# A change to a kernel

A Trainium2 kernel in Tile. Each change is traced through the code before it is run; then its result is given, and at the end why.

## The inputs

From the reference program:

~~~python
D_MODEL = 1024
BATCH = 1
SEQ = 2048
DEPTH = 1
DEC_BATCH = 1
DEC_SEQ = 64
PAST_LEN = 2048
CHUNK = 64
HEAD_DIM = 64
SSM_WIDTH = D_MODEL // 2
SSM_HEADS = SSM_WIDTH // HEAD_DIM
SSM_GROUPS = 2
D_STATE = 128
CONV_W = 4
CONV_DIM = SSM_WIDTH + 2 * SSM_GROUPS * D_STATE
ATTN_WIDTH = D_MODEL - SSM_WIDTH
ATTN_HEADS = ATTN_WIDTH // HEAD_DIM
KV_HEADS = 2
Q_PER_KV = ATTN_HEADS // KV_HEADS
WINDOW = 128
WIN_CHUNKS = WINDOW // CHUNK
D_FF = 256 * math.ceil(8 * D_MODEL / (3 * 256))
IN_COLS = SSM_WIDTH + CONV_DIM + SSM_HEADS + ATTN_WIDTH + 2 * KV_HEADS * HEAD_DIM
V_COL_START = IN_COLS - KV_HEADS * HEAD_DIM
LN_EPS = 1e-5
RMS_EPS = 1e-5
DEEPNORM_ALPHA = (2.0 * DEPTH) ** 0.25
DEEPNORM_BETA = (8.0 * DEPTH) ** -0.25
kernel_name = 'hymba_ssd_swa_sink_alibi_deepnorm_stream_step'
~~~

The reference program's inputs, by name, type and shape:

~~~text
x_prompt: float32 [1, 2048, 1024]
x_sample: float32 [1, 64, 1024]
state_conv: float32 [1, 1, 3, 1024]
state_ssm: float32 [1, 1, 8, 64, 128]
cache_k: float32 [1, 1, 128, 2, 64]
cache_v: float32 [1, 1, 128, 2, 64]
w_in: float32 [1, 1024, 2312]
conv_w: float32 [1, 4, 1024]
conv_b: float32 [1, 1024]
dt_bias: float32 [1, 8]
a_log: float32 [1, 8]
d_skip: float32 [1, 8]
ssm_norm_w: float32 [1, 512]
attn_sinks: float32 [1, 8]
w_out: float32 [1, 1024, 1024]
ln1_g: float32 [1, 1024]
ln1_b: float32 [1, 1024]
w_gate: float32 [1, 1024, 2816]
w_up: float32 [1, 1024, 2816]
w_down: float32 [1, 2816, 1024]
ln2_g: float32 [1, 1024]
ln2_b: float32 [1, 1024]
~~~

## The kernel

This version passes the check below. Parts that the changes do not touch are left out, as marked.

~~~python
import math
from contextlib import ExitStack
from itertools import zip_longest
import concourse.bass as bass
import concourse.tile as tile
from concourse import mybir
from concourse.bass_isa import ReduceOp
from concourse.masks import make_identity
from concourse._compat import with_exitstack
F16 = mybir.dt.float16
BF16 = mybir.dt.bfloat16
F32 = mybir.dt.float32
U32 = mybir.dt.uint32
I32 = mybir.dt.int32
AF = mybir.ActivationFunctionType
ALU = mybir.AluOpType
AX = mybir.AxisListType
PSUM = bass.MemoryType.PSUM
DRAM = bass.MemoryType.DRAM
P = 128
D = 1024
KC = D // P
SEQ = 2048
DSEQ = 64
BLK = 256
NB = SEQ // BLK
DFF = 2816
NF = DFF // P
NP_ = NF // 2
NH = 8
XB = 8
HI = {}
LO = {}
AT = (4,6,7,8)
ALPHA = 2.0 ** 0.25
LN_EPS = 1e-5
RMS_EPS = 1e-5
COL_X, COL_B, COL_C, COL_DT, COL_Q, COL_K = 512, 1024, 1280, 1536, 1544, 2056
VO = 128
DTO = 256
KVW = 264
BK, BV, BQ, BX, BB, BC, BZ = 8, 8, 4, 2, 6, 7, 0
TP = 1.0 / 3.0
@with_exitstack
def layer_kernel(ctx: ExitStack, tc: tile.TileContext, I, O, consts):
    nc = tc.nc
    V, S, G, T, Q = nc.vector, nc.scalar, nc.gpsimd, nc.tensor, nc.sync
    cp = ctx.enter_context(tc.tile_pool(name="cp", bufs=1))
    small = ctx.enter_context(tc.tile_pool(name="small", bufs=4))
    es_w = ExitStack()
    ap_ = es_w.enter_context(tc.tile_pool(name="apool", bufs=9, side="right"))
    dp = ctx.enter_context(tc.tile_pool(name="dp", bufs=1, space=DRAM))
    psm = ctx.enter_context(tc.tile_pool(name="psm", bufs=2, space=PSUM))
    xp = I["x_prompt"].rearrange("b l d -> (b l) d")
    xs = I["x_sample"].rearrange("b l d -> (b l) d")
    def pool(name, stack, **kw):
        return stack.enter_context(tc.tile_pool(name=name, reuse_waits="tile", **kw))
    def bc_ap(ap1d, n):
        return bass.AP(tensor=ap1d.tensor, offset=ap1d.offset, ap=[[0, P], [1, n]])
    def scale_from(amax, inv, s, top=2.0 ** 13, tag="", ps=None):
        pm = small.tile([P, 1], F32, tag="pm" + tag, name="pm")
        if ps is None:
            G.partition_all_reduce(pm, amax, P, ReduceOp.absmax)
        else:
            T.matmul(ps, amax.to_broadcast([P, P]), ident, start=True, stop=True)
            V.tensor_reduce(out=pm, in_=ps, op=ALU.max, axis=AX.X)
        scale_bits(pm, inv, s, top, tag)
    def max3():
        return psx[0].tile([P, P], F32, tag="max", name="pmx")
    psx = []
    def scale_bits(pm, inv, s, top=2.0 ** 13, tag=""):
        pb = small.tile([P, 1], F32, tag="pb" + tag, name="pb")
        V.tensor_scalar(out=pb.bitcast(U32), in0=pm.bitcast(U32), scalar1=0x7F000000, scalar2=0x7F000000,
                        op0=ALU.bitwise_and, op1=ALU.bitwise_xor)
        V.tensor_scalar(out=s, in0=pb, scalar1=2.0 ** 60, scalar2=top, op0=ALU.min, op1=ALU.mult)
        V.reciprocal(inv, s)
    def absmax(out, in_):
        ax = {2: AX.X, 3: AX.XY, 4: AX.XYZ}[len(in_.shape)]
        V.tensor_reduce(out=out, in_=in_, op=ALU.max, axis=ax, apply_absolute_value=True)
    def rsqrt(v, y, n, L=P, tag="rsw"):
        w = small.tile([P, 4], F32, tag=tag, name="rsw")[:L, :n]
        V.tensor_scalar(out=y.bitcast(I32), in0=v.bitcast(I32), scalar1=1, scalar2=None,
                        op0=ALU.arith_shift_right)
        V.tensor_scalar(out=y.bitcast(I32), in0=y.bitcast(I32), scalar1=-1, scalar2=0x5F3759DF,
                        op0=ALU.mult, op1=ALU.add)
        for _ in range(3):
            V.tensor_tensor(out=w, in0=y, in1=y, op=ALU.mult)
            V.scalar_tensor_tensor(out=w, in0=w, scalar=-0.5, in1=v, op0=ALU.mult, op1=ALU.mult)
            V.scalar_tensor_tensor(out=y, in0=w, scalar=1.5, in1=y, op0=ALU.add, op1=ALU.mult)
    def rsqrt1(v, eps, y, L=P):
        w = small.tile([P, 1], F32, tag="rsw1", name="rsw1")[:L]
        V.tensor_scalar(out=v, in0=v, scalar1=eps, scalar2=0.5, op0=ALU.add, op1=ALU.mult)
        V.tensor_scalar(out=y.bitcast(I32), in0=v.bitcast(I32), scalar1=1, scalar2=None,
                        op0=ALU.arith_shift_right)
        V.tensor_scalar(out=y.bitcast(I32), in0=y.bitcast(I32), scalar1=-1, scalar2=0x5EF759DF - 2 ** 31,
                        op0=ALU.mult, op1=ALU.add)
        for _ in range(3):
            V.scalar_tensor_tensor(out=w, in0=y, scalar=v, in1=y, op0=ALU.mult, op1=ALU.mult)
            V.scalar_tensor_tensor(out=y, in0=w, scalar=-1.5, in1=y, op0=ALU.add, op1=ALU.mult)
    def mm3(out, lh, ll, rh, rl, start=True, stop=True, resume=False):
        kw = {"skip_group_check": True} if resume else {}
        T.matmul(out, lh, rh, start=start, stop=False, **kw)
        T.matmul(out, lh, rl, start=False, stop=False, **kw)
        T.matmul(out, ll, rh, start=False, stop=stop, **kw)
    es_a, es_e = ExitStack(), ExitStack()
    ea = pool("ea", es_a, bufs=1, side="right")
    def load_x(src, r0, n, b):
        L = min(n, P)
        ts_ = []
        for t in range((n + P - 1) // P):
            if n < P:
                xt = [ea.tile([P, 512], F32, tag="tmp", bufs=4, name=f"x{b}_{t}_{kk}") for kk in range(2)]
                for kk in range(2):
                    Q.dma_start(out=xt[kk][:L], in_=src[r0:r0 + L, kk * 512:kk * 512 + 512])
            else:
                x_ = ea.tile([P, D], F32, tag="x", bufs=2, name=f"x{b}_{t}")
# ... lines 117 to 120 left out
    def scale_x(ts_, n, ps=None):
        L = min(n, P)
        am = small.tile([P, 2], F32, tag="xam", name="xam")
# ... lines 124 to 130 left out
        am1 = small.tile([P, 1], F32, tag="am", name="am1")
        V.tensor_tensor(out=am1, in0=am[:, 0:1], in1=am[:, 1:2], op=ALU.max)
        xinv = small.tile([P, 2], F32, tag="xinv", name="xinv")
        scale_from(am1, xinv[:, 0:1], xinv[:, 1:2], tag="x", ps=ps)
        return ts_, xinv
    def split_x(ts_, xinv, n, b, parts=False, ps=None):
        L = min(n, P)
        w = min(n, BLK)
        xs_ = [[ea.tile([P, 4, w], F16, tag=f"xh{w}", bufs=XB if w == BLK else 4, name=f"x{b}_{hl}_{kk}")
                for kk in range(2)] for hl in range(2)]
        def part(t, kk):
                xt = ts_[t]
                pt = (ps or psm).tile([P, 4, P], F32, tag="sm" if ps else "mm", name="ptx")
                for k in range(4):
                    T.transpose(pt[:, k, :L], xt[kk][:L, k * P:k * P + P], ident[:L, :L])
                h = xs_[0][kk][:, :, t * P:t * P + L]
                lo = xs_[1][kk][:, :, t * P:t * P + L]
                S.activation(h, pt[:, :, :L], AF.Identity, scale=xinv[:, 1:2])
                V.scalar_tensor_tensor(out=lo, in0=pt[:, :, :L], scalar=xinv[:, 1:2], in1=h,
                                       op0=ALU.mult, op1=ALU.subtract)
# ... lines 151 to 158 left out
    def fetch_w(i, rawp):
        raw = rawp.tile([P, KC, KVW], F32, tag="raw", name=f"raw{i}")
# ... lines 161 to 181 left out
    ident = cp.tile([P, P], F32, name="ident")
    make_identity(nc, ident)
    invw = cp.tile([P, 9], F32, name="invw")
    wsc = cp.tile([P, 9], F32, name="wsc")
    ones = cp.tile([P, 1], F32, name="ones")
    G.memset(ones, 1.0)
    nd = [dp.tile([P, 2, D], F32, name=f"nd{b}", tag=f"nd{b}") for b in range(NB + 1)]
    hd = [[dp.tile([P, 2, 4, P], F16, name=f"hd{b}_{i}", tag=f"hd{b}_{i}") for i in range(8)] for b in range(NB)]
    hds = dp.tile([P, 2, 2, 4, DSEQ], F16, name="hds", tag="hds")
    wsd = [[[dp.tile([P, 2, 4, P], F16, name=f"ws{p}_{m}_{i}", tag=f"ws{p}_{m}_{i}") for i in range(8)]
            for m in range(2)] for p in range(NP_)]
    mix = [dp.tile([P, 2, 2, 2, 4, P] if b < NB else [P, 2, 1, 2, 4, DSEQ], F16, name=f"mix{b}", tag=f"mix{b}")
# ... lines 194 to 198 left out
    def load_w(i, raw):
        w = 256 if i < 8 else KVW
        am = small.tile([P, 1], F32, tag="am", name="am")
        wt = ap_.tile([P, 2, KC, KVW], F16, tag="A", name=f"w{i}")
# ... lines 203 to 219 left out
    ixs = [cp.tile([P, 9], F32, name=f"ix{i}") for i in range(2)]
    xh0 = [split_x(*x_first[0], DSEQ, NB, ps=pss)]
    def first_w(i, raw):
        wA[i] = load_w(i, raw)
        if i == 8:
            xh0.append(split_x(*x_first[1], BLK, 0, ps=pss))
        for j in range(2):
            V.tensor_tensor(out=ixs[j][:, i:i + 1], in0=invw[:, i:i + 1], in1=x_first[j][1][:, 0:1], op=ALU.mult)
    first_w(8, raw8)
    first_w(6, raw6)
    vc = e1.tile([P, P], F32, tag="v", bufs=5, name="vc")
    Q.dma_start(out=vc, in_=I["cache_v"].rearrange("o b t g d -> (o b t) (g d)"))
    vmc = small.tile([P, 1], F32, tag="vmx", bufs=8, name="vmc")
    absmax(vmc, vc)
    ss = ea.tile([P, 4, P], F32, tag="tmp", bufs=4, name="ss")
    Q.dma_start(out=ss, in_=I["state_ssm"].rearrange("o b (j h) p n -> (o b h p) j n", h=2))
    first_w(7, fetch_w(7, rawp))
    triu = e1.tile([P, P], F32, name="triu")
    Q.dma_start(out=triu, in_=consts["triu"])
    abias = e1.tile([P, 4, 192], F32, name="abias")
    sel = cp.tile([P, NH], BF16, name="sel")
# ... lines 241 to 244 left out
    par = cp.tile([P, 84], F32, name="par")
    dts_b = cp.tile([P, NH], F32, name="dtb")
    a_neg = cp.tile([P, NH], F32, name="a_neg")
    dcol = cp.tile([P, 4], F32, name="dcol")
    sink = cp.tile([P, 4], F32, name="sink")
    invm = cp.tile([P, 9], F32, name="invm")
    hsc = cp.tile([P, 2], F32, name="hsc")
    eps = cp.tile([P, 1], F32, name="eps")
    G.memset(eps, 1.0)
    CW = lambda i, c: par[:, i * 8 + c:i * 8 + c + 1]
    CB = lambda c: par[:, 32 + c:33 + c]
    NW = lambda c: par[:, 40 + c:41 + c]
    G1 = par[:, 44:52]
    B1 = par[:, 52:60]
    with tc.tile_pool(name="ld", bufs=1) as ld:
        rows = ld.tile([P, P], F32, name="rows")
# ... lines 261 to 266 left out
        pp = psc.tile([P, P], F32, tag="at", name="pp")
# ... lines 268 to 270 left out
        hv = ld.tile([P, 4, NH], F32, name="hv")
# ... lines 272 to 281 left out
        gm = ld.tile([P, 2], F32, name="gm")
        absmax(gm[:, 0:1], G1)
        absmax(gm[:, 1:2], B1)
        gm2 = ld.tile([P, 2], F32, name="gm2")
        G.partition_all_reduce(gm2, gm, P, ReduceOp.absmax)
        hb = ld.tile([P, 1], F32, name="hb")
# ... lines 288 to 292 left out
    if True:
        def proj_pair(i, xh, n, cols=(0, 1)):
            w = wA[i]
            ps = psm.tile([P, 2, 256], F32, tag="mm", name=f"mm{i}")
            for c in cols:
                for k in range(KC):
                    mm3(ps[:, c, :n], w[:, 0, k, c * P:c * P + P], w[:, 1, k, c * P:c * P + P],
                        xh(0, k, 0, n), xh(1, k, 0, n), start=(k == 0), stop=(k == KC - 1))
            return ps
        def softplus_da(dtr, n, dt, dA):
            sh = [P, 2, NH]
            na = small.tile(sh, F32, tag="sp1", name="na")[:, :n]
            V.scalar_tensor_tensor(out=na, in0=dtr, scalar=-1.0, in1=dtr, op0=ALU.mult, op1=ALU.min)
            u = small.tile(sh, F32, tag="sp2", name="u")[:, :n]
            S.activation(u, na, AF.Exp)
            r = small.tile(sh, F32, tag="sp3", name="r")[:, :n]
            V.tensor_scalar(out=r, in0=u, scalar1=2.0, scalar2=None, op0=ALU.add)
            V.reciprocal(r, r)
            s_ = small.tile(sh, F32, tag="sp4", name="s_")[:, :n]
            V.tensor_tensor(out=s_, in0=u, in1=r, op=ALU.mult)
            t = small.tile(sh, F32, tag="sp5", name="t")[:, :n]
            V.tensor_tensor(out=t, in0=s_, in1=s_, op=ALU.mult)
            q = small.tile(sh, F32, tag="sp6", name="q")[:, :n]
# ... lines 316 to 321 left out
        def in_proj(b, st, xh, ixw):
            sample = b == NB
            n = DSEQ if sample else BLK
            L = min(n, P)
# ... lines 326 to 329 left out
            kT = e1.tile([P, P + BLK], F32, tag="kT", bufs=2, name=f"kT{b}")
            if not sample and b > 0:
                G.tensor_copy(kT[:, :P], st["prev"]["kT"][:, BLK:BLK + P])
            if sample:
                kc_ = e1.tile([P, P], F32, tag="v", bufs=5, name="kc_")
                Q.dma_start(out=kc_[:, :P], in_=I["cache_k"].rearrange("o b t g d -> (o b t) (g d)"))
                pk = psc.tile([P, 512], F32, tag="at", name="pk")
# ... lines 337 to 339 left out
            psv = psm.tile([P, 512], F32, tag="mm", name="psv").rearrange("p (t c) -> p t c", t=2)
# ... lines 341 to 344 left out
            dtr = small.tile([P, 2, NH], F32, tag="dtr", name="dtr")
            for t in range(nt):
# ... lines 347 to 350 left out
                v = e1.tile([P, P], F32, tag="v", bufs=5, name=f"v{b}_{t}")
# ... lines 352 to 355 left out
                vmx = small.tile([P, 1], F32, tag="vmx", bufs=8, name="vmx")
# ... lines 357 to 360 left out
            dt = small.tile([P, 2, NH], F32, tag="dt", name="dt")
            dA = small.tile([P, 2, NH], F32, tag="dA", name="dA")
# ... lines 363 to 366 left out
            bm_ = small.tile([P, 1], F32, tag="bm", name="bm")
# ... lines 368 to 371 left out
            msc = small.tile([P, 1], F32, tag="msc", name="msc")
            if sample or b == 0:
                scale_from(bm_, invm[:, b:b + 1], msc, tag="m")
            xT = e1.tile([P, 4, BLK], F32, tag="xT", bufs=2, name=f"xT{b}")
            bcT = e1.tile([P, 4, BLK], F32, tag="bcT", bufs=2, name=f"bcT{b}")
            hist = small.tile([P, 3, 8], F32, tag="hist", bufs=3, name=f"hist{b}")
            for i, (wi, dst, c2) in enumerate(((6, bcT, 0), (7, bcT, 2), (2, xT, 0), (3, xT, 2))):
# ... lines 379 to 381 left out
                cin = ea.tile([P, 2, BLK + 3], F32, tag="cin", bufs=4, name=f"cin{b}_{i}")
# ... lines 383 to 385 left out
                cc = ea.tile([P, 2, BLK], F32, tag="tmp", bufs=4, name="cc")[:, :, :n]
# ... lines 387 to 391 left out
                th = ea.tile([P, 2, BLK], F32, tag="tmp", bufs=4, name="th")[:, :, :n]
# ... lines 393 to 395 left out
            zs = e1.tile([P, 4, BLK], F32, tag="zs", bufs=2, name=f"zs{b}")
            for i in range(2):
                yield
                ps = proj_pair(i, xh, n)
                zt = ea.tile([P, 2, BLK], F32, tag="tmp", bufs=4, name="zt")[:, :, :n]
                th = ea.tile([P, 2, BLK], F32, tag="tmp", bufs=4, name="zth")[:, :, :n]
# ... lines 402 to 406 left out
            for i in range(2):
                yield
                ps = proj_pair(4 + i, xh, n)
                q = e1.tile([P, 4, 2, 64], F32, tag="q", bufs=4, name=f"q{b}_{i}")
# ... lines 411 to 415 left out
        def mixers(st, Sst):
            b, n = st["b"], st["n"]
            L, nt = st["L"], st["nt"]
            for t in range(nt):
                my = eb.tile([P, 2, 4, L], F16, tag="my", bufs=4, name=f"my{b}_{t}")
                late = (st["bm"], b) if t == 0 and not st["sample"] and b else None
                Sst = ssd_tile(t, L, st["xT"], st["bcT"], st["zs"], st["dt"], st["dA"], Sst, my, st["msc"], late)
                Q.dma_start(out=mix[b][:, 0, t], in_=my)
            for t in range(nt):
                mo = eb.tile([P, 2, 4, L], F16, tag="mo", bufs=3, name=f"mo{b}_{t}")
# ... lines 426 to 429 left out
        def softplus_da_L(dtr, dt, dA, L):
            G.memset(dtr[:, 1], 0.0)
            G.memset(dtr[64:, 0], 0.0)
            softplus_da(dtr, 2, dt, dA)
        def ssd_tile(t, L, xT, bcT, zs, dt, dA, Sst, my, msc, late):
            tok = slice(t * P, t * P + L)
            dAt, dtt = dA[:L, t], dt[:L, t]
            pB = pss.tile([P, 512], F32, tag="sm", name="pB")
# ... lines 438 to 440 left out
            d3 = eb.tile([P, P], F32, tag="d3", bufs=1, name="d3")
# ... lines 442 to 445 left out
            c3 = eb.tile([P, P], BF16, tag="c3", bufs=1, name="c3")[:, :L]
# ... lines 447 to 450 left out
            cs = small.tile([P, NH], F32, tag="cs", name="cs")
            V.tensor_copy(cs[:L], pB[:L, 256:264])
            btok = eb.tile([P, 256], F32, tag="bt", bufs=1, name="btok")
            S.activation(btok[:L], pB[:L, :256], AF.Copy)
            te = small.tile([P, 2, NH], F32, tag="te", name="te")
            if L < P:
                G.memset(te[:, 0], 0.0)
            ex = eb.tile([P, 4, P], F32, tag="ex", bufs=1, name="ex")
            pcb = pss.tile([P, 2, 256], F32, tag="sm", name="pcb")
# ... lines 460 to 463 left out
            cbm = eb.tile([P, 2, P], F32, tag="cbm", bufs=1, name="cbm")
# ... lines 465 to 467 left out
            for g in range(2):
                cum = pss.tile([P, 4, P], F32, tag="sm", name="cum")
# ... lines 470 to 475 left out
                seg = eb.tile([P, 4, P], F32, tag="seg", bufs=3, name="seg")
# ... lines 477 to 489 left out
            px = pss.tile([P, 512], F32, tag="sm", name="px")
            for j in range(4):
                T.transpose(px[:L, j * P:j * P + P], xT[:, j, tok], ident)
            xdt = eb.tile([P, NH, 64], F32, tag="xdt", bufs=1, name="xdt")
            V.tensor_tensor(out=xdt[:L], in0=px[:L].rearrange("p (h d) -> p h d", d=64),
                            in1=dtt.unsqueeze(2).to_broadcast([L, NH, 64]), op=ALU.mult)
            xw = eb.tile([P, NH, 64], F32, tag="xw", bufs=1, name="xw")
            G.tensor_tensor(out=xw[:L], in0=xdt[:L], in1=te[:L, 0].unsqueeze(2).to_broadcast([L, NH, 64]),
                            op=ALU.mult)
            po = pss.tile([P, 4, P], F32, tag="sm", name="po")
            for j in range(4):
                T.matmul(po[:, j, :L], Sst[:, j * P:j * P + P], bcT[:, 2 + j // 2, tok], start=True, stop=True)
            y = eb.tile([P, 4, P], F32, tag="tmpb", bufs=4, name="y")
            V.tensor_tensor(out=y[:, :, :L], in0=po[:, :, :L], in1=ex[:, :, :L], op=ALU.mult)
            pd = pss.tile([P, 4, P], F32, tag="sm", name="pd")
# ... lines 505 to 511 left out
            pS = pss.tile([P, 512], F32, tag="sm", name="pS")
# ... lines 513 to 515 left out
            Sn = e1.tile([P, 512], F32, tag="S", bufs=2, name="Sn")
# ... lines 517 to 520 left out
            sq = eb.tile([P, 4, P], F32, tag="tmpb", bufs=4, name="sq")
            S.activation(sq[:, :, :L], y[:, :, :L], AF.Square)
            pn = pss.tile([P, 512], F32, tag="sm", name="pn")
# ... lines 524 to 527 left out
            vv = small.tile([P, 2], F32, tag="vv", name="vv")
            V.tensor_scalar(out=vv[:L], in0=pn[:L, 256:258], scalar1=1.0 / 256.0, scalar2=RMS_EPS,
                            op0=ALU.mult, op1=ALU.add)
            rs = small.tile([P, 2], F32, tag="rs", name="rs")
            rsqrt(vv[:L], rs[:L], 2, L)
            V.tensor_scalar(out=rs[:L], in0=rs[:L], scalar1=msc[:L], scalar2=None, op0=ALU.mult)
            pr = pss.tile([P, 2, P], F32, tag="sm", name="pr")
            for g in range(2):
                T.matmul(pr[:, g, :L], rs[:L, g:g + 1].to_broadcast([L, P]), ident[:L, :L], start=True, stop=True)
            ms = eb.tile([P, 4, P], F32, tag="tmpb", bufs=4, name="ms")
            for g in range(2):
# ... lines 539 to 543 left out
        def attn_chunk(b, ci, sample, qT, kT, vt, mo, msc):
            first = b == 0 and not sample
            nk = 192 if not first else min(192, 64 * ci + 64)
            k0 = 64 * ci + 192 - nk
            if first and ci < 2:
                segs = [(vt[1], 0, nk, 0)]
            elif ci % 2 == 0:
# ... lines 551 to 553 left out
            pv = [psc.tile([P, 2, 256], F32, tag="at", name="pscr") for g in range(2)]
# ... lines 555 to 558 left out
            scp = eb.tile([P, 832], F32, tag="sc", bufs=2, name="sc")
            sc = scp[:, 64:].rearrange("p (i k) -> p i k", i=4)
            if len(segs) == 2 and segs[0][1]:
                G.memset(scp[:, :64], 0.0)
            m = small.tile([P, 4], F32, tag="m", name="m")
# ... lines 564 to 568 left out
            nm = small.tile([P, 4], F32, tag="nm", name="nm")
            V.tensor_scalar(out=nm, in0=m, scalar1=-1.0, scalar2=None, op0=ALU.mult)
            es = small.tile([P, 4], F32, tag="es", name="es")
# ... lines 572 to 574 left out
            dn = small.tile([P, 4], F32, tag="dn", name="dn")
# ... lines 576 to 581 left out
            PT = []
            for s_, (v, r0, r1, c0) in enumerate(segs):
                ptp = psc.tile([P, 4, P], F32, tag="at", name="ptp")
                PT.append(eb.tile([P, 4, P], F32, tag="PT", bufs=3, name="PT"))
# ... lines 586 to 589 left out
            pov = psc.tile([P, 4, 64], F32, tag="at", name="pov")
# ... lines 591 to 598 left out
        def finish(st, co, so, ko, vo, sample):
            n, L = st["n"], st["L"]
            ph = pss.tile([P, 512], F32, tag="sm", name="ph")
            T.transpose(ph[:24, :P], st["hist"].rearrange("p i c -> p (i c)"), ident)
            ot = eb.tile([P, 512], F32, tag="tmpb", bufs=4, name="ot")
            V.tensor_copy(ot[:24, :P], ph[:24, :P])
            Q.dma_start(out=co.rearrange("o b i (c p) -> (o b i c) p", p=P), in_=ot[:24, :P])
            pS = pss.tile([P, 512], F32, tag="sm", name="pSo")
            for j in range(4):
                T.transpose(pS[:, j * P:j * P + P], st["S"][:, j * P:j * P + P], ident)
            ot2 = eb.tile([P, 4, P], F32, tag="tmpb", bufs=4, name="ot2")
# ... lines 610 to 613 left out
            pk = pss.tile([P, 512], F32, tag="sm", name="pko")
            T.transpose(pk[:, :P], st["kT"][:, n:n + P], ident)
            ot3 = eb.tile([P, 512], F32, tag="tmpb", bufs=4, name="ot3")
# ... lines 617 to 624 left out
    zh = cp.tile([P, 3, 8], F32, name="zh")
    G.memset(zh, 0.0)
    vm0 = small.tile([P, 1], F32, tag="vmx", bufs=8, name="vm0")
    G.memset(vm0, 0.0)
    hs = par[:, 60:84].rearrange("p (i c) -> p i c", i=3)
    pS0 = psc.tile([P, 512], F32, tag="at", name="pS0")
    for j in range(4):
        T.transpose(pS0[:, j * P:j * P + P], ss[:, j], ident)
    S1 = e1.tile([P, 512], F32, tag="S", bufs=2, name="S1")
# ... lines 634 to 637 left out
    def ahead(b):
        if len(nxt) == 1:
            ts_, xinv = scale_x(nxt[0], BLK, pss.tile([P, P], F32, tag="sm", name="pxm") if b > 1 else None)
            nxt[:] = (xinv,) + split_x(ts_, xinv, BLK, b, parts=True)
# ... lines 642 to 650 left out
    S0 = e1.tile([P, 512], F32, tag="S", bufs=2, name="S0")
    G.memset(S0, 0.0)
    mixers(st, S0)
    woi = cp.tile([P, 2], F32, name="woi")
    wos = cp.tile([P, 4], F32, name="wos")
    wo = []
    def prep_wo():
        raws = []
        am8 = small.tile([P, KC], F32, tag="am8", name="am8")
        wov = I["w_out"].rearrange("o e d -> (o e) d")
        for k2 in range(4):
            raw = ap_.tile([P, 2, D], F32, tag="A", name=f"wor{k2}")
            for i in range(2):
# ... lines 664 to 670 left out
                junk = eb.tile([P, D], F16, tag="tmpb", bufs=4, name="junk")
# ... lines 672 to 674 left out
        am = small.tile([P, 1], F32, tag="am", name="amo")
        absmax(am, am8)
        scale_from(am, woi[:, 0:1], woi[:, 1:2], ps=pss.tile([P, P], F32, tag="sm", name="pwm"))
        V.tensor_scalar(out=wos, in0=par[:, 40:44], scalar1=woi[:, 1:2], scalar2=None, op0=ALU.mult)
        V.tensor_scalar(out=woi[:, 0:1], in0=woi[:, 0:1], scalar1=1.0 / ALPHA, scalar2=None, op0=ALU.mult)
        for k in range(KC):
            if k % 2 == 0:
                wt = ap_.tile([P, 2, 2, D], F16, tag="A", name=f"wo{k}")
# ... lines 683 to 696 left out
    for b in range(1, NB):
        xinv, xh, _ = nxt
        nxt = []
        ixw = small.tile([P, 9], F32, tag="ixw", name="ixw")
# ... lines 701 to 703 left out
        for i, _ in enumerate(in_proj(b, st, xh, ixw)):
            if b + 1 < NB and i == 1:
                nxt.append(load_x(xp, (b + 1) * BLK, BLK, b + 1))
            if b + 1 < NB and i in AT:
                ahead(b + 1)
                nxt[2]()
        del st["prev"]
        if b == NB - 1:
            gb1 = ap_.tile([P, 2, D], F32, tag="A", name="gb1")
# ... lines 713 to 718 left out
    def layer_norm(r, L, eps_, mu_r):
        bs = small.tile([P, 2, 6], F32, tag="bs", name="bs")
        for c in range(2):
            V.bn_stats(out=bs[:L, c], in_=r[:, c * 512:c * 512 + 512])
        ag = small.tile([P, 2], F32, tag="ag", name="ag")
        V.bn_aggr(out=ag[:L], in_=bs[:L])
        V.tensor_scalar(out=ag[:L, 1:2], in0=ag[:L, 1:2], scalar1=eps_, scalar2=None, op0=ALU.add)
        V.tensor_copy(mu_r[:L, 0:1], ag[:L, 0:1])
        rsqrt(ag[:L, 1:2], mu_r[:L, 1:2], 1, L, "rsw2")
    es_2 = ExitStack()
    p2 = pool("p2", es_2, bufs=1, side="right")
    gs_ = cp.tile([P, KC], F32, name="gs_")
    bs_ = cp.tile([P, KC], F32, name="bs_")
    V.tensor_scalar(out=gs_, in0=G1, scalar1=hsc[:, 1:2], scalar2=None, op0=ALU.mult)
    V.tensor_scalar(out=bs_, in0=B1, scalar1=hsc[:, 1:2], scalar2=None, op0=ALU.mult)
    def op_rows(b, t, iv):
        L = P if b < NB else DSEQ
        mt = [p2.tile([P, 2, 4, L], F16, tag="mt", bufs=5, name=f"mt{b}_{t}") for kk in range(2)]
        for kk in range(2):
            Q.dma_start(out=mt[kk], in_=mix[b][:, kk, t])
        r = p2.tile([P, D], F32, tag="x", bufs=4, name="x2")[:L]
        Q.dma_start(out=r, in_=(xp[b * BLK + t * P:b * BLK + t * P + L] if b < NB else xs))
        for hh in range(2):
            cs = slice(hh * 512, hh * 512 + 512)
            ps = psm.tile([P, 512], F32, tag="mm", name="pso")
# ... lines 744 to 748 left out
        mr = small.tile([P, 2], F32, tag="mr", name="mr")
        layer_norm(r, L, LN_EPS / ALPHA ** 2, mr)
        V.tensor_scalar(out=r, in0=r, scalar1=mr[:L, 0:1], scalar2=mr[:L, 1:2],
                        op0=ALU.subtract, op1=ALU.mult)
        return r
    hbs, B0, direct = {}, {}, set()
    def op_cols(b, t, r, trp, trt):
        L = P if b < NB else DSEQ
        hb = hbs.setdefault(b, {})
        for kk in range(2):
            pt = trp.tile([P, 4, P], F32, tag=trt, name="pth")
            for k in range(4):
                T.transpose(pt[:, k, :L], r[:, (4 * kk + k) * P:(4 * kk + k + 1) * P], ident[:L, :L])
            h = p2.tile([P, 4, P], F32, tag="hs", bufs=4, name="hs32")
# ... lines 763 to 770 left out
        def put(out, x, i=None):
            here = b < 4 and i in B0
            ht = B0[i][:, b] if here else p2.tile([P, 2, 4, L], F16, tag="ht", bufs=3, name=f"ht{b}")
            S.activation(ht[:, 0], x, AF.Copy)
            V.tensor_tensor(out=ht[:, 1], in0=x, in1=ht[:, 0], op=ALU.subtract)
            if here:
                direct.add((b, i))
            else:
                Q.dma_start(out=out, in_=ht)
# ... lines 780 to 795 left out
    def out_proj(blocks, trp, trt, todo=None):
        for b in blocks:
            iv = small.tile([P, 1], F32, tag="iv", name="iv")
            V.tensor_tensor(out=iv, in0=invm[:, b:b + 1], in1=woi[:, 0:1], op=ALU.mult)
            for t in range(2 if b < NB else 1):
                r = op_rows(b, t, iv)
                if todo:
                    op_cols(*todo)
                todo = (b, t, r, trp, trt)
        return todo
    EARLY = (0, 1)
# ... lines 807 to 812 left out
    ORD = (1, 6, 2, 7, 5, 4, 3)
    def b_tiles(pool_, h, order):
        return {i: pool_.tile([P, 4, 2, 4, P], F16, tag="B", bufs=len(order), name=f"B{h}_{i}") for i in order}
# ... lines 816 to 823 left out
    invs = cp.tile([P, NP_, 3], F32, name="invs")
    wts = {}
    def w_tiles(p, m, order):
        return {i: p3.tile([P, 2, 4, P], F16, tag=f"w{m}", bufs=10, name=f"w{m}_{p}_{i}") for i in order}
    def bound(raw, junk):
        am = small.tile([P, 2], F32, tag="am2", name="am2")
        for j in range(2):
            S.activation(junk, raw[:, j], AF.Abs, accum_out=am[:, j:j + 1])
        V.tensor_tensor(out=am[:, 0:1], in0=am[:, 0:1], in1=am[:, 1:2], op=ALU.max)
        return am[:, 0:1]
    def prep_w(p, m):
        raw = p3.tile([P, KC, 256], F32, tag="raw", bufs=2, name=f"raw{m}_{p}")
# ... lines 836 to 838 left out
        sc = small.tile([P, 1], F32, tag="fsc", name="fsc")
# ... lines 840 to 844 left out
        def put(i, x):
            S.activation(w[i][:, 0], x, AF.Identity, scale=sc)
            V.scalar_tensor_tensor(out=w[i][:, 1], in0=x, scalar=sc, in1=w[i][:, 0], op0=ALU.mult, op1=ALU.subtract)
            Q.dma_start(out=wsd[p][m][i], in_=w[i])
# ... lines 849 to 861 left out
    def prep_d(h, p):
        raw = p3.tile([P, 2, D], F32, tag="raw", bufs=2, name=f"rawd_{p}")
        Q.dma_start(out=raw, in_=wdv[:, p])
        w = {i: p3r.tile([P, 2, 512], F16, tag="wd", bufs=9, name=f"wd_{p}_{i}")
             for i in ((0,) + ORD if scheme(h, p) else (1, 0, 2, 3))}
        am = bound(raw, w[0].rearrange("p l d -> p (l d)"))
        sc = small.tile([P, 1], F32, tag="fsc", name="fsc")
# ... lines 869 to 872 left out
        def put(i, x):
            S.activation(w[i][:, 0], x, AF.Identity, scale=sc)
            V.scalar_tensor_tensor(out=w[i][:, 1], in0=x, scalar=sc, in1=w[i][:, 0], op0=ALU.mult, op1=ALU.subtract)
# ... lines 876 to 888 left out
    def scheme(h, p):
        return h == 1 and p < NP_ - 2
    def load_ws(p, m, order):
        wts[p, m] = w_tiles(p, m, order)
        for i in order:
            Q.dma_start(out=wts[p, m][i], in_=wsd[p][m][i])
    def get_w(h, p, m):
        if p >= NP_:
            h, p = h + 1, 0
        if h == 2:
            return
        if m == 2:
            prep_d(h, p)
        elif h == 0:
            prep_w(p, m)
        else:
            load_ws(p, m, ORD + (0,))
    sB = p3.tile([P, 2, 2, 4, DSEQ], F16, name="sB")
    Q.dma_start(out=sB, in_=hds)
    gb = {}
    def tmp():
        return p3r.tile([P, 512], F32, tag="a", bufs=10, name="a")
    class Group:
        def __init__(self, B, rows):
            self.B, self.rows, self.acts, self.h = B, rows, {}, rows[0][0][0] // 4
            self.sub = B is sB
            self.q0, self.nq = rows[0][0][0] % 4, len(rows)
            self.qs = slice(self.q0, self.q0 + self.nq)
    ACC = {1: ("a", True), 6: ("b", True), 2: ("a", False), 7: ("c", True), 5: ("d", True), 4: ("c", False),
           3: ("d", False)}
    def products_sample(w):
        ps = psp.tile([P, 2, DSEQ], F32, tag="p", name="pss")
        for f in range(2):
            for kk in range(2):
                a = w[((1, 2), (0, 4))[f][kk]]
                for k in range(4):
                    mm3(ps[:, f], a[:, 0, k], a[:, 1, k], sB[:, kk, 0, k], sB[:, kk, 1, k],
                        start=(kk + k == 0), stop=(kk == 1 and k == 3))
        return ps
    def products(w, g):
        s, B = {}, g.B
        tile4 = lambda x: x.rearrange("p (b c) -> p b c", b=4)[:, :g.nq]
        for i in ORD:
            bk, first = ACC[i]
            if first:
                s[bk] = psp.tile([P, 4, P], F32, tag="p", name="ps")[:, :g.nq]
            ps = s[bk]
            for k in range(4):
                mm3(ps, w[i][:, 0, k], w[i][:, 1, k], B[i][:, g.qs, 0, k], B[i][:, g.qs, 1, k],
                    start=first and k == 0, stop=k == 3, resume=not first)
            if i == 1:
                s["u"] = tile4(tmp())
                S.activation(s["u"], ps, AF.Copy)
            elif i == 6:
                V.tensor_tensor(out=s["u"], in0=ps, in1=s["u"], op=ALU.add)
            elif i == 7:
                s["7"] = tile4(tmp())
                S.activation(s["7"], ps, AF.Copy)
            elif i == 5:
                s["5"] = tile4(tmp())
                S.activation(s["5"], ps, AF.Copy)
                G.tensor_tensor(out=s["7"], in0=s["7"], in1=s["5"], op=ALU.add)
            elif i == 4:
                s["21"] = tile4(tmp())
                V.tensor_tensor(out=s["21"], in0=ps, in1=s["u"], op=ALU.add)
            elif i == 3:
                s["12"] = tile4(tmp())
                V.tensor_tensor(out=s["12"], in0=ps, in1=s["u"], op=ALU.add)
                V.tensor_tensor(out=s["7"], in0=s["7"], in1=s["u"], op=ALU.add)
                s["22"], s["11"] = s["7"], s["a"]
        return s
    CS = ("11", "12", "21", "22")
    def gate(p, groups):
        ig = invs[:, p, 0:1]
        for g in groups:
            if g.sub:
                ps = products_sample(wts[p, 0])
                g.sg = p3r.tile([P, 2, DSEQ], F32, tag="sgs", bufs=2, name="sgs")
                S.activation(g.sg, ps, AF.Silu, scale=ig)
                continue
            s = products(wts[p, 0], g)
            g.sg = {}
            for c in CS:
                o = s["5"] if c == "11" else s[c]
                S.activation(o, s[c], AF.Silu, scale=ig)
                g.sg[c] = o
    def up(h, p, groups):
        iu = invs[:, p, 1:2]
        for g in groups:
            am = small.tile([P, 4], F32, tag="ama", name="ama")
            if g.sub:
                o = g.sg
                V.scalar_tensor_tensor(out=o, in0=products_sample(wts[p, 1]), scalar=iu, in1=o,
                                       op0=ALU.mult, op1=ALU.mult)
                absmax(am[:, 0:1], o)
            else:
                s = products(wts[p, 1], g)
                for j, c in enumerate(CS):
                    o = s["5"] if c == "11" else s[c]
                    V.scalar_tensor_tensor(out=o, in0=s[c], scalar=iu, in1=g.sg[c], op0=ALU.mult, op1=ALU.mult)
                    absmax(am[:, j:j + 1], o)
                    s[c] = o
                absmax(am[:, 0:1], am)
            asc = small.tile([P, 1], F32, tag="asc", name="asc")
            ai = small.tile([P, 1], F32, tag="ai", bufs=8, name="ai")
            scale_from(am[:, 0:1], ai, asc, 2.0 ** 11 if scheme(h, p) and not g.sub else 2.0 ** 13,
                       ps=max3())
            act = {}
            g.acts[p] = act, ai
            def split(at, x):
                S.activation(at[:, 0], x, AF.Identity, scale=asc)
                V.scalar_tensor_tensor(out=at[:, 1], in0=x, scalar=asc, in1=at[:, 0], op0=ALU.mult, op1=ALU.subtract)
            def put(i, x):
                if g.nq == 4:
                    act[i] = p3r.tile([P, 2, 4, P], F16, tag="act", bufs=7, name="act")
                else:
                    if i % 2:
                        two[0] = p3r.tile([P, 2, 2, 2, P], F16, tag="act", bufs=7, name="act2")
                    act[i] = two[0][:, (i - 1) % 2]
                split(act[i], x)
            two = [None]
            if g.sub:
                at = p3r.tile([P, 2, 2, DSEQ], F16, tag="acts", bufs=2, name="acts")
                split(at, o)
                for f in range(2):
                    act[f] = at[:, :, f]
                continue
            a11, a12, a21, a22 = s["11"], s["21"], s["12"], s["22"]
            put(1, a11)
            if not scheme(h, p):
                put(2, a12)
                put(3, a21)
                put(4, a22)
                continue
            put(4, a22)
            G.tensor_tensor(out=a22, in0=a21, in1=a22, op=ALU.add)
            G.tensor_tensor(out=a21, in0=a11, in1=a21, op=ALU.subtract)
            G.tensor_tensor(out=a11, in0=a22, in1=a11, op=ALU.subtract)
            put(6, a11)
            put(2, a12)
            put(7, a21)
            put(5, a22)
            G.tensor_tensor(out=a12, in0=a12, in1=a11, op=ALU.subtract)
            put(3, a12)
    accs = {}
    def acc_init(b, t):
        L = P if b < NB else DSEQ
        if b < NB:
            a = accs[b, t] = p3r.tile([P, D], F32, tag="acc", bufs=8, name=f"acc{b}_{t}")
        else:
            a = accs[b, t] = p3.tile([P, 2, D], F32, tag="raw", bufs=2, name="accn")[:, 0]
        Q.dma_start(out=a[:L], in_=nd[b][:L, t])
    def norms2():
        gb[2] = p3.tile([P, 2, D], F32, tag="raw", bufs=2, name="gb")
        for j, nm in enumerate(("ln2_g", "ln2_b")):
            Q.dma_start(out=gb[2][:, j], in_=bc_ap(I[nm], D))
    def add_to(acc, cs, ps, ai):
        V.scalar_tensor_tensor(out=acc[:, cs], in0=ps, scalar=ai, in1=acc[:, cs], op0=ALU.mult, op1=ALU.add)
    HALF = (slice(0, 512), slice(512, 1024))
    def down_sample(p, g):
        (act, aw), wd = g.acts[p], wts[p, 2]
        pd = psm.tile([P, KC, DSEQ], F32, tag="mm", name="pdt")
        for c in range(KC):
            cs = slice(c % 4 * P, c % 4 * P + P)
            for f in range(2):
                w = wd[((1, 0), (2, 3))[f][c // 4]]
                mm3(pd[:, c], w[:, 0, cs], w[:, 1, cs], act[f][:, 0], act[f][:, 1], start=(f == 0), stop=(f == 1))
        if p == 0:
            accs["s"] = p3r.tile([P, KC, DSEQ], F32, name="accs")
            V.tensor_scalar(out=accs["s"], in0=pd, scalar1=aw, scalar2=None, op0=ALU.mult)
        else:
            V.scalar_tensor_tensor(out=accs["s"], in0=pd, scalar=aw, in1=accs["s"], op0=ALU.mult, op1=ALU.add)
        if p == NP_ - 1:
            acc_init(NB, 0)
            r = accs[NB, 0][:DSEQ]
            for hh in range(2):
                pt = psm.tile([P, 512], F32, tag="mm", name="pst")
                for c in range(4):
                    T.transpose(pt[:DSEQ, c * P:c * P + P], accs["s"][:, 4 * hh + c], ident)
                V.tensor_tensor(out=r[:, HALF[hh]], in0=pt[:DSEQ], in1=r[:, HALF[hh]], op=ALU.add)
    def down_rows(p, g, row, end=False):
        (act, aw), wd = g.acts[p], wts[p, 2]
        b, t = row
        for hh in range(2):
            pd = (psp.tile([P, 512], F32, tag="p", name="pds") if end else
                  psm.tile([P, 512], F32, tag="mm", name="pds"))
            for f in range(2):
                w = wd[((1, 0), (2, 3))[f][hh]]
                a = act[1 + f + 2 * t][:, :, b % 4 - g.q0]
                mm3(pd, a[:, 0], a[:, 1], w[:, 0], w[:, 1], start=(f == 0), stop=(f == 1))
            add_to(accs[row], HALF[hh], pd, aw)
    DORD = (1, 2, 7, 5, 6, 4, 3)
    DACC = {1: ("a", True), 6: ("a", False), 2: ("b", True), 7: ("c", True), 5: ("d", True), 4: ("c", False),
            3: ("d", False)}
    def down(p, g, b):
        (act, ai), wd = g.acts[p], wts[p, 2]
        r1, r2 = accs[b, 0], accs[b, 1]
        c1, c2 = HALF
        if p == 0:
            accs[b, "u"] = p3r.tile([P, 512], F32, tag="accu", bufs=4, name=f"accu{b}")
        u = accs[b, "u"]
        bank = {}
        for i in DORD:
            bk, first = DACC[i]
            if first:
                bank[bk] = (psm.tile([P, 512], F32, tag="mm", name="pd") if bk in "ab" else
                            psp.tile([P, 512], F32, tag="p", name="pd"))
            ps = bank[bk]
            mm3(ps, act[i][:, 0, b % 4], act[i][:, 1, b % 4], wd[i][:, 0], wd[i][:, 1], start=first, stop=True,
                resume=not first)
            if i == 6 and p == 0:
                S.activation(u, ps, AF.Identity, scale=ai)
            elif i == 6:
                add_to(u, slice(0, 512), ps, ai)
            else:
                r, cs = {1: (r1, c1), 2: (r1, c1), 7: (r2, c2), 5: (r2, c2), 4: (r2, c1), 3: (r1, c2)}[i]
                add_to(r, cs, ps, ai)
        if not scheme(g.h, p + 1):
            for r, cs in ((r1, c2), (r2, c1), (r2, c2)):
                G.tensor_tensor(out=r[:, cs], in0=r[:, cs], in1=u, op=ALU.add)
    def row_stats(r, L, mu, var):
        junk = p3r.tile([P, 2, 512], F16, tag="wd", bufs=9, name="junk").rearrange("p l d -> p (l d)")[:L]
        sm = small.tile([P, 2], F32, tag="sm", bufs=2, name="sm")
        S.activation(junk, r, AF.Identity, accum_out=sm[:L, 0:1])
        V.tensor_scalar(out=mu, in0=sm[:L, 0:1], scalar1=1.0 / D, scalar2=None, op0=ALU.mult)
        V.tensor_scalar(out=sm[:L, 0:1], in0=sm[:L, 0:1], scalar1=-1.0 / D, scalar2=None, op0=ALU.mult)
        S.activation(junk, r, AF.Square, bias=sm[:L, 0:1], accum_out=sm[:L, 1:2])
        V.tensor_scalar(out=var, in0=sm[:L, 1:2], scalar1=1.0 / D, scalar2=None, op0=ALU.mult)
    def last(rows, end):
        b, n = rows[0][0], len(rows)
        L = P if b < NB else DSEQ
        mv = small.tile([P, 2, 2], F32, tag="mv", bufs=2, name="mv")[:L]
        rs = small.tile([P, 2], F32, tag="mr", name="rs2")[:L, :n]
        nb = small.tile([P, 2], F32, tag="nb", name="nb")[:L, :n]
        with tc.high_priority(offset=PRI):
            for j, row in enumerate(rows):
                r = accs[row][:L]
                if end and j == 0 and b != 7:
                    row_stats(r, L, mv[:, 0, 0:1], mv[:, 0, 1:2])
                else:
                    bs = small.tile([P, 2, 6], F32, tag="bs", name="bs")
                    for c in range(2):
                        V.bn_stats(out=bs[:L, c], in_=r[:, c * 512:c * 512 + 512])
                    V.bn_aggr(out=mv[:, j], in_=bs[:L])
            for j in range(n):
                rsqrt1(mv[:, j, 1:2], LN_EPS / ALPHA ** 2, rs[:, j:j + 1], L)
                if not end:
                    V.scalar_tensor_tensor(out=nb[:, j:j + 1], in0=mv[:, j, 0:1], scalar=-1.0, in1=rs[:, j:j + 1],
                                           op0=ALU.mult, op1=ALU.mult)
        for j, row in enumerate(rows):
            r = accs[row][:L]
            if end:
                V.scalar_tensor_tensor(out=r, in0=r, scalar=mv[:, j, 0:1], in1=gb[2][:L, 0],
                                       op0=ALU.subtract, op1=ALU.mult)
                V.scalar_tensor_tensor(out=r, in0=r, scalar=rs[:, j:j + 1], in1=gb[2][:L, 1],
                                       op0=ALU.mult, op1=ALU.add)
            else:
                S.activation(r, r, AF.Identity, scale=rs[:, j:j + 1], bias=nb[:, j:j + 1])
                V.tensor_tensor(out=r, in0=r, in1=gb[2][:L, 0], op=ALU.mult)
                G.tensor_tensor(out=r, in0=r, in1=gb[2][:L, 1], op=ALU.add)
            c0 = b * BLK + j * P
            Q.dma_start(out=(O["y_p"].rearrange("b l d -> (b l) d")[c0:c0 + P] if b < NB else
                             O["y_s"].rearrange("b l d -> (b l) d")), in_=r)
    PRI = 400
    def prod(q, g, rows):
        if rows is g.rows[0]:
            ai = g.acts[q][1]
            V.tensor_tensor(out=ai, in0=ai, in1=invs[:, q, 2:3], op=ALU.mult)
        if g.sub:
            down_sample(q, g)
            return
        if q == 0:
            for row in rows:
                acc_init(*row)
        if scheme(g.h, q):
            down(q, g, rows[0][0])
            return
        for row in rows:
            down_rows(q, g, row, g.nq < 4)
    def flush(pend):
        if not pend:
            return
        p, groups = pend
        if p == NP_ - 1:
            norms2()
        for g in reversed(groups):
            for rows in g.rows:
                prod(p, g, rows)
                if p == NP_ - 1:
                    last(rows, False)
    for m in range(3):
        get_w(0, 0, m)
    pend = None
    blocks = lambda b0, b1: [[(b, 0), (b, 1)] for b in range(b0, b1)]
    for h in range(2):
        Bt = {**(b_tiles(p3, h, ORD[:5]) if h else B0), **b_tiles(p3r, h, ORD[5:])}
        for i in ORD:
            for q in range(4):
                if h or (q, i) not in direct:
                    Q.dma_start(out=Bt[i][:, q], in_=hd[4 * h + q][i])
        groups = [Group(Bt, blocks(4 * h, 4 * h + 4))]
        if h == 1:
            groups.append(Group(sB, [[(NB, 0)]]))
        for p in range(NP_ - 2 if h else NP_):
            gate(p, groups)
            flush(pend)
            get_w(h, p + 1, 0)
            if p or h:
                get_w(h, p, 2)
            up(h, p, groups)
            get_w(h, p + 1, 1)
            pend = (p, groups)
    p, p1 = NP_ - 2, NP_ - 1
    ga, gs, gb_ = Group(Bt, blocks(4, 6)), groups[1], Group(Bt, blocks(6, 8))
    gate(p, [ga, gs])
    flush(pend)
    get_w(1, p1, 0)
    get_w(1, p, 2)
    up(1, p, [ga, gs])
    get_w(1, p1, 1)
    gate(p1, [ga, gs])
    load_ws(p, 0, ORD)
    get_w(1, p1, 2)
    up(1, p1, [ga, gs])
    load_ws(p, 1, ORD)
    gate(p, [gb_])
    norms2()
    for g in (gs, ga):
        for rows in g.rows:
            prod(p, g, rows)
            prod(p1, g, rows)
    load_ws(p1, 0, ORD)
    up(1, p, [gb_])
    load_ws(p1, 1, ORD)
    for g in (gs, ga):
        for rows in g.rows:
            last(rows, True)
    gate(p1, [gb_])
    for rows in gb_.rows:
        prod(p, gb_, rows)
    up(1, p1, [gb_])
    for rows in gb_.rows:
        prod(p1, gb_, rows)
        last(rows, True)
_INS = ['x_prompt', 'x_sample', 'state_conv', 'state_ssm', 'cache_k', 'cache_v', 'w_in', 'conv_w', 'conv_b',
        'dt_bias', 'a_log', 'd_skip', 'ssm_norm_w', 'attn_sinks', 'w_out', 'ln1_g', 'ln1_b', 'w_gate', 'w_up',
        'w_down', 'ln2_g', 'ln2_b']
_OUTS = [('y_p', (1, 2048, 1024)), ('y_s', (1, 64, 1024)), ('conv_p', (1, 1, 3, 1024)),
         ('ssm_p', (1, 1, 8, 64, 128)), ('k_p', (1, 1, 128, 2, 64)), ('v_p', (1, 1, 128, 2, 64)),
         ('conv_s', (1, 1, 3, 1024)), ('ssm_s', (1, 1, 8, 64, 128)), ('k_s', (1, 1, 128, 2, 64)),
         ('v_s', (1, 1, 128, 2, 64))]
def _constants():
    import numpy as np
    triu = np.triu(np.ones((P, P), np.float32))
    q = np.arange(64)[:, None] + 128
    dist = np.abs(q - np.arange(192)[None, :]).astype(np.float32)
    abias = np.zeros((P, 4, 192), np.float32)
    for jj in range(2):
        for g in range(2):
            for hp in range(2):
                abias[64 * jj:64 * jj + 64, 2 * g + hp] = -(2.0 ** -(4 * g + 2 * hp + jj + 1)) * dist
    return {"triu": triu, "abias": abias}
def build(shapes):
    import numpy as _np
    import concourse.bacc as _bacc
    nc = _bacc.Bacc("TRN2", target_bir_lowering=False, num_devices=1, dynamic_dma_scratch_size=1024)
    I = {k: nc.dram_tensor(f"in_{k}", shapes[k], F32, kind="ExternalInput").ap() for k in _INS}
    C = {k: nc.dram_tensor(f"c_{k}", v.shape, F32, kind="ExternalInput").ap() for k, v in _constants().items()}
    O = {k: nc.dram_tensor(f"out_{k}", s, F32, kind="ExternalOutput").ap() for k, s in _OUTS}
    with tile.TileContext(nc, schedule_with_timeline_sim=True) as tc:
        layer_kernel(tc, I, O, C)
    return nc
def kernel(**inputs):
    import numpy as _np
    from concourse.bass_utils import run_bass_kernel_spmd as _run
    arrays = {f"in_{k}": _np.ascontiguousarray(inputs[k]) for k in _INS}
    arrays.update({f"c_{k}": v for k, v in _constants().items()})
    nc = build({k: inputs[k].shape for k in _INS})
    r = _run(nc, [arrays], core_ids=[0])
    return tuple(r.results[0][f"out_{k}"] for k, _ in _OUTS)
~~~

## The check

Each version is built for the chip and then run in the instruction-level simulator with its race detector on. The run must end, and the outputs must be finite and agree with the reference within bounds. A version can fail by a data race, a semaphore race, a deadlock, NaN or inf, wrong values, a read of memory that it has not written, or a refusal by the build. The simulator fills memory that was never written with NaN and refuses most reads of bytes that still belong to an earlier tile. Tile gives a tile its slot at its first write; tiles of one tag take their slots in the order in which the code first writes them, while other ready work may be reordered; a deadlock over slots is found when the kernel is built. The race detector takes semaphore waits and drains, with what follows from them, as order. Queue order serves between TensorE's matmuls and transposes, except in the row-tile case below; on another engine it does not order a compute instruction's write after an earlier compute instruction's read, whatever the distance. It also counts as data races, when nothing orders them, two engines on one PSUM bank and 32-partition quadrant, reads included; two matmuls from different row tiles of one tiling mode into one bank and quadrant; and two Pool instructions in which different Q7 cores both read or both write the same 16 partitions, the cores being counted from each operand's start partition. A wait on an engine's compute instruction covers its earlier compute instructions. Most reads of SBUF or PSUM bytes last written under another tensor's name are refused, padding included.

## Change 1, to the kernel above

~~~diff
--- before.py
+++ after.py
@@ -1108,7 +1108,7 @@
                 G.tensor_tensor(out=r[:, cs], in0=r[:, cs], in1=u, op=ALU.add)
     def row_stats(r, L, mu, var):
         junk = p3r.tile([P, 2, 512], F16, tag="wd", bufs=9, name="junk").rearrange("p l d -> p (l d)")[:L]
-        sm = small.tile([P, 2], F32, tag="sm", bufs=2, name="sm")
+        sm = small.tile([P, 2], F32, tag="sm", bufs=6, name="sm")
         S.activation(junk, r, AF.Identity, accum_out=sm[:L, 0:1])
         V.tensor_scalar(out=mu, in0=sm[:L, 0:1], scalar1=1.0 / D, scalar2=None, op0=ALU.mult)
         V.tensor_scalar(out=sm[:L, 0:1], in0=sm[:L, 0:1], scalar1=-1.0 / D, scalar2=None, op0=ALU.mult)
@@ -1117,14 +1117,14 @@
     def last(rows, end):
         b, n = rows[0][0], len(rows)
         L = P if b < NB else DSEQ
-        mv = small.tile([P, 2, 2], F32, tag="mv", bufs=2, name="mv")[:L]
-        rs = small.tile([P, 2], F32, tag="mr", name="rs2")[:L, :n]
+        mv = small.tile([P, 2, 2], F32, tag="mv", bufs=6, name="mv")[:L]
+        rs = small.tile([P, 2], F32, tag="rs2", bufs=6, name="rs2")[:L, :n]
         nb = small.tile([P, 2], F32, tag="nb", name="nb")[:L, :n]
         with tc.high_priority(offset=PRI):
             for j, row in enumerate(rows):
                 r = accs[row][:L]
-                if end and j == 0 and b != 7:
-                    row_stats(r, L, mv[:, 0, 0:1], mv[:, 0, 1:2])
+                if end and (b == 6 or j == 0 and b != 7):
+                    row_stats(r, L, mv[:, j, 0:1], mv[:, j, 1:2])
                 else:
                     bs = small.tile([P, 2, 6], F32, tag="bs", name="bs")
                     for c in range(2):
@@ -1224,9 +1224,9 @@
         for rows in g.rows:
             last(rows, True)
     gate(p1, [gb_])
+    up(1, p1, [gb_])
     for rows in gb_.rows:
         prod(p, gb_, rows)
-    up(1, p1, [gb_])
     for rows in gb_.rows:
         prod(p1, gb_, rows)
         last(rows, True)
~~~

### Trace

1. The diff, hunk by hunk.
 - `row_stats`: `small` tag "sm" goes from 2 to 6 slots of [P,2] F32.
 - `last`, tiles: "mv" goes from 2 to 6 slots of [P,2,2]; `rs` leaves tag "mr" (4 slots) for a new tag "rs2" with 6 slots.
 - `last`, branch: for block 6 at the end both rows use `row_stats`, and the outputs are indexed by `j`. This touches `mv`, "sm" and the junk tile in tag "wd".
 - Tail: `up(1, p1, [gb_])` moves before the two `prod(p, gb_, rows)` calls. This touches "act", "a", "ai", psp "p", "max" and `wts`.

2. Space. "sm" gains 4 × 8 B, "mv" 4 × 16 B and "rs2" 6 × 8 B: 144 B per partition, or 448 B if every slot is rounded to 32 B. "mr" keeps its slots for `op_rows`. The SBUF total cannot be formed, since many allocations are left out. The growth is small and remains a residual risk.

3. Are "rs2", "mv" and "sm" written before they are read? `rsqrt1(..., rs[:, j:j + 1], L)` writes each column of `rs` for j in 0..n-1, starting with the shift into `y`, before the final `scalar=rs[:, j:j + 1]` reads it. For b=6, j=0 writes `mv[:, 0, 0:1]` and `mv[:, 0, 1:2]`, and j=1 writes `mv[:, 1, 0:1]` and `mv[:, 1, 1:2]`. For b=7 both rows take `bn_aggr(out=mv[:, j])`. For b=4 and 5, j=0 takes `row_stats` and j=1 `bn_aggr`. For b=8, n is 1. No element is read unwritten. `nb` is unwritten when `end` holds, and unread as well.

4. Is the index j=1 arithmetic right? The first pass accumulates the row sum, `mu` gets sum/1024, and `sm` becomes -sum/1024. Square with that bias accumulates the squared deviations, and `var` gets them/1024. That is the mean and population variance that the other branch supplies. ScalarE computes func(scale·in + bias) with a [P,1] bias and an accumulator output, as the Trainium skill's ScalarE page states. The operands are legal.

5. Can the extra junk tile starve "wd", which has 9 slots? By the tail, `prep_d` for p=9 and p=10 made four tiles each, because `scheme(1, 9)` and `scheme(1, 10)` are false. At most eight are live through the gb_ products, so at least one slot remains. Junk tiles come in order for b=8, 4, 5, then 6 j=0 and 6 j=1. Each is released after its own Square activation, and needs nothing later than itself. At worst the ninth slot serves them in turn.

6. Does "act", 7 slots, suffice after the move? With nq=2, `put` opens a tile at i=1 and at i=3, so two tiles per `up`. First writes in order: ga p (A1,A2), ga p1 (A3,A4), gb_ p (A5,A6), gb_ p1 (A7,A8). A8 needs an eighth slot, or the release of A1. A1's readers are in `prod(p, g, rows)` for ga, written before `up(1, p, [gb_])`. At `up(1, p1, [gb_])` only A5..A8 remain unconsumed: four. The products of gb_ now read A5,A6 later, but no allocation needs them freed.

7. Tag "a", 10 slots: `gate(p1, [gb_])` makes five tiles, four of them kept in `g.sg`; `up` makes five more. The results of `up(1, p, [gb_])` end at their splits, earlier. `prod` takes no "a" tile, so the order in that tag is the old one. "ai" has 8 slots, and six tiles (gs, ga and gb_, each p and p1) bound the live ones.

8. PSUM tag "p": `products` opens banks a, b, c, d and all are last read inside the same `up`. `down_rows` with `end` true opens one "pds" tile per half, read at once by `add_to`. The new order is four tiles of `up`, then the pds tiles. No release depends on a later instruction. Each is its own tile, so two engines never share a live bank without Tile's edges.

9. Are the moved reads the right data? `up` uses `wts[p1, 1]`, reloaded by `load_ws(p1, 1, ORD)` earlier in the code, and `g.sg` from `gate(p1, [gb_])` directly above. It stores under `g.acts[10]`; `prod(p, gb_, rows)` reads `g.acts[9]` and `wts[9, 2]`, which `up` does not overwrite. `prod` scales each `ai` once, on `rows is g.rows[0]`. The additions to `accs[row]` keep the order p then p1 per row. `acc_init` for blocks 6 and 7 ran at q=0.

10. Are added accesses ordered? Same-engine rewrites of `sm` and the two junk writes are traced instructions on Tile tiles, and no critical section encloses them, so Tile emits the waits. The second `row_stats` uses fresh "sm" and "wd" tiles.

11. Weighing: no fault followed. The riskiest new access is the eighth "act" tile, closed by the ga products written before `up(1, p, [gb_])`. A few hundred bytes of SBUF stay uncounted. The forecast is a pass.

Verdict before the run: it passes the check (chance of passing: 87 in 100).

### Result

The version passed the check. It also gave the right result on a Trainium2 chip.

## Why change 1 passed

A near version read memory that it had not written, or went out of bounds:

~~~text
RuntimeError: Attempt to read data for sbuf tensor mv_25470 (id: 2714) accessed memory that's potentially conflicting with
  - mv_25056 (line 1120, id: 2683)
~~~

From that version to this one:

~~~diff
--- before.py
+++ after.py
@@ -1109,5 +1109,5 @@
     def row_stats(r, L, mu, var):
         junk = p3r.tile([P, 2, 512], F16, tag="wd", bufs=9, name="junk").rearrange("p l d -> p (l d)")[:L]
-        sm = small.tile([P, 2], F32, tag="sm", bufs=2, name="sm")
+        sm = small.tile([P, 2], F32, tag="sm", bufs=6, name="sm")
         S.activation(junk, r, AF.Identity, accum_out=sm[:L, 0:1])
         V.tensor_scalar(out=mu, in0=sm[:L, 0:1], scalar1=1.0 / D, scalar2=None, op0=ALU.mult)
@@ -1118,6 +1118,6 @@
         b, n = rows[0][0], len(rows)
         L = P if b < NB else DSEQ
-        mv = small.tile([P, 2, 2], F32, tag="mv", bufs=2, name="mv")[:L]
-        rs = small.tile([P, 2], F32, tag="mr", name="rs2")[:L, :n]
+        mv = small.tile([P, 2, 2], F32, tag="mv", bufs=6, name="mv")[:L]
+        rs = small.tile([P, 2], F32, tag="rs2", bufs=6, name="rs2")[:L, :n]
         nb = small.tile([P, 2], F32, tag="nb", name="nb")[:L, :n]
         with tc.high_priority(offset=PRI):
@@ -1125,5 +1125,5 @@
                 r = accs[row][:L]
                 if end and (b == 6 or j == 0 and b != 7):
-                    row_stats(r, L, mv[:, 0, 0:1], mv[:, 0, 1:2])
+                    row_stats(r, L, mv[:, j, 0:1], mv[:, j, 1:2])
                 else:
                     bs = small.tile([P, 2, 6], F32, tag="bs", name="bs")
~~~

With `end and (b == 6 or j == 0 and b != 7)`, block 6 sends both rows through `row_stats`, so the easiest break was the second column of `mv`. The line that holds is `row_stats(r, L, mv[:, j, 0:1], mv[:, j, 1:2])`: the j=1 call writes mean and variance there before `rsqrt1(mv[:, j, 1:2], ...)` and the later `scalar=mv[:, j, 0:1]` read them.

The near version has the same branch but passes `mv[:, 0, 0:1], mv[:, 0, 1:2]` for both rows. Row 1's figures overwrite row 0's and column 1 of that tile stays unwritten. Its message has a read of `mv_25470` meeting bytes of `mv_25056`, an earlier tile of that name. The message does not name the reading instruction; likely it is the j=1 `rsqrt1`. The rule comes from the check: most reads of bytes that still belong to an earlier tile are refused.

The slot counts differ too, yet more slots write no column. Six slots with index 0 is not run.

Moving `up(1, p1, [gb_])` holds because the products of ga, which free its "act" tiles, are written before `up(1, p, [gb_])`. The move stands in both versions compared, so the message says nothing against it.

The trace in hindsight. The forecast was right. Step 3 decided it: for b=6 it listed the writes to `mv[:, 0, ...]` and `mv[:, 1, ...]` and found no element read unwritten, which is exactly what the near version lacks. Recounted: 32 + 64 + 48 = 144 B, or 14 slots of 32 B = 448 B; four "wd" tiles for each of two pairs, eight of 9 slots; eight "act" tiles over 7 slots; five "a" tiles twice in 10; six "ai" in 8. The result settles the space doubt of step 2, whose total rested on left-out allocations. Step 8 gave no slot count for `psp`, whose pool line is left out, and argued from release order; the build's success agrees.

To carry over. When a branch that ran for one row is widened to more rows, check that its output index follows the row, so that every column read afterwards is written in that tile.
